# A change to a kernel

A Trainium2 kernel in raw Bass. Each change is traced through the code before it is run; then its result is given, and at the end why.

## The inputs

From the reference program:

~~~python
D_MODEL = 1024
BATCH = 1
SEQ = 256
DEPTH = 1
LRU_WIDTH = 1024
LRU_HEADS = 16
LRU_HEAD_DIM = LRU_WIDTH // LRU_HEADS
LRU_CONV = 4
LRU_C = 8.0
HYENA_WIDTH = 1024
HYENA_ORDER = 2
HYENA_CONV = 3
FILTER_EMB = 33
FILTER_BANDS = (FILTER_EMB - 1) // 2
FILTER_HIDDEN = 64
DECAY_FAST = 0.3
DECAY_SLOW = 1.5
DECAY_TARGET = 1e-2
N_BRANCHES = 2
IN_COLS = 2 * LRU_WIDTH + (HYENA_ORDER + 1) * HYENA_WIDTH + N_BRANCHES * D_MODEL
N_EXPERTS = 16
CAPACITY_FACTOR = 2
D_FF_EXPERT = 2 * D_MODEL
EPS = 1e-6
DEPTH_2 = 2
CHUNK = 64
N_MEM = 256
HEAD_DIM = 64
A_HEADS = 6
A_WIDTH = A_HEADS * HEAD_DIM
A_DECAY_LORA = 32
A_ICLR_LORA = 32
A_VRES_LORA = 32
A_GATE_LORA = 64
A_GN_EPS = 64e-5
A_PROJ = 3 * A_WIDTH + A_DECAY_LORA + A_ICLR_LORA + A_GATE_LORA
B_HEADS = 6
B_WIDTH = B_HEADS * HEAD_DIM
B_PREV_CHUNKS = 8
B_BAND = (B_PREV_CHUNKS + 1) * CHUNK
REL_MAX = 256
N_REL = CHUNK - 1 + REL_MAX + 1
C_GROUPS = 4
C_GROUP_DIM = 64
C_WIDTH = C_GROUPS * C_GROUP_DIM
X_HEADS = 4
def setup_inputs(seed=0):
    out = dict(first_inputs(seed))
    for name, value in second_inputs(seed + 1).items():
        if name != "x":
            out[name + "_2"] = value
    return out
def setup_inputs(seed=0):
    import zlib
    import numpy as np
    out = dict(_drawn_inputs(seed))
    spreads = {}
    factors = {'g_mix': 3.905,
     'lru_b_r': 8.0,
     'lru_b_i': 8.0,
     'conv_b_b': 8.0,
     'filt_b1': 5.806,
     'filt_b2': 2.816,
     'filt_freq': 8.0,
     'g_ffn': 3.399,
     'g_final': 4.459,
     'a_k_k_2': 8.0,
     'a_gn_b_2': 6.207,
     'b_q_gain_2': 5.756,
     'b_k_gain_2': 5.164,
     'norm_cross_2': 4.269,
     'norm_mem_2': 2.908,
     'x_q_gain_2': 4.378,
     'x_k_gain_2': 4.433}
    for name, (base, spread) in spreads.items():
        noise = np.random.default_rng([zlib.crc32(name.encode()), seed]).standard_normal(out[name].shape)
        drawn = base * np.exp(spread * noise) if base else spread * noise
        out[name] = __import__('jax').numpy.asarray(drawn.astype(out[name].dtype))
    for name, factor in factors.items():
        out[name] = (out[name] * factor).astype(out[name].dtype)
    return out
~~~

## The kernel

This version passes the check below. Parts that the changes do not touch are left out, as marked.

~~~python
import math
from contextlib import ExitStack
import numpy as np
import concourse.bass as bass
from concourse import mybir
F32 = mybir.dt.float32
F32R = mybir.dt.float32r
ALU = mybir.AluOpType
ACT = mybir.ActivationFunctionType
AXX = mybir.AxisListType.X
P = 128
T = 256
TT = T // P
D = 1024
KD = D // P
SLOT = 2048
RING = 4
EXPERTS, CAP, FE = 16, 32, 2048
EPS = 1e-6
LAYERS = 2
FF = 2816
FSTEPS = FF // 256
AW = 384
HP = AW // P
NPB = 21
# ... lines 26 to 31 left out
    cols, at = {}, 0
# ... lines 33 to 47 left out
    cols, at = {}, 0
# ... lines 49 to 75 left out
    for half in range(2):
# ... lines 77 to 90 left out
    tt = np.linspace(0.0, 1.0, T, dtype=f4)[:, None]
# ... lines 92 to 94 left out
    lo, hi = math.log(1e-2) / 1.5, math.log(1e-2) / 0.3
# ... lines 96 to 99 left out
    for part, first, count in (("a_x", 0, 4), ("hy_v", 8, 4), ("hy_x1", 12, 4), ("hy_x2", 16, 4),
                               ("a_gate", 4, 4), ("gates", 20, 8)):
# ... lines 102 to 105 left out
    after = []
    def ffn(l, which):
        for f in range(FSTEPS + 1):
            if f < FSTEPS:
                after.append(((which, l, "gate", f), f, f"{which}_wi", (l, f)))
                after.append(((which, l, "up", f), f, f"{which}_wi", (l, FSTEPS + f)))
            if f:
                after.append(((which, l, "down", f - 1), f - 1, f"{which}_wo", (l, f - 1)))
# ... lines 114 to 125 left out
        self.banks, self.sems, self.reader, self.count, self.at = banks, sems, [], [], {}
        seen = {"act": 0, "dve": 0, None: 0}
        for g, (key, reader) in enumerate(plan):
# ... lines 129 to 133 left out
    def bank(self, key):
        return self.banks[self.at[key] % 4]
    def was_read(self, eng, key):
        g = self.at[key]
        eng.wait_ge(self.sems[self.reader[g]], self.count[g])
    def claim(self, pe, key):
        g = self.at[key]
        assert g == self.next, (key, g, self.next)
        self.next += 1
        if g >= 4 and self.reader[g - 4]:
            pe.wait_ge(self.sems[self.reader[g - 4]], self.count[g - 4])
        return self.banks[g % 4]
# ... lines 146 to 152 left out
    def ffn(l, which):
        for f in range(FSTEPS):
            plan.append(((which, l, "gate", f), "act"))
            plan.append(((which, l, "up", f), "dve"))
# ... lines 157 to 172 left out
        for kind in range(2):
# ... lines 174 to 178 left out
        for tt in range(TT):
# ... lines 180 to 185 left out
        for half in range(2):
# ... lines 187 to 193 left out
    for tt in range(TT):
# ... lines 195 to 224 left out
        for kind in range(3):
# ... lines 226 to 231 left out
        for tt in range(TT):
# ... lines 233 to 267 left out
def program(nc, A, out):
    ctx = ExitStack()
    with ctx:
# ... lines 271 to 277 left out
        def S(name):
            if name not in sems:
                sems[name] = ctx.enter_context(nc.semaphore(name))
            return sems[name]
        PCOL, npc = param_columns()
        CCOL, ncc = constant_columns()
        par = sb("par", [P, npc])
        con = sb("con", [P, ncc])
        ring = [sb(f"ring{i}", [P, SLOT]) for i in range(RING)]
        x = sb("x", [P, KD, T])
        sq = sb("sq", [P, KD, T])
        rstd = sb("rstd", [P, T])
        tiny = sb("tiny", [P, 64])
        v_first = sb("v_first", [P, HP, T])
# ... lines 292 to 298 left out
        psd = [ctx.enter_context(nc.psum_tensor(f"psd{i}", [P, 512], F32)) for i in range(4)]
# ... lines 300 to 307 left out
        def pc(name, i=0, lo=0, hi=P):
            return par[lo:hi, PCOL[name] + i:PCOL[name] + i + 1]
        def cst(name, n):
            return con[:, CCOL[name]:CCOL[name] + n]
        ident, ones, bones = cst("ident", P), cst("ones", P), cst("bones", P)
        eps_col = con[:, CCOL["eps"]:CCOL["eps"] + 1]
        gneps_col = con[:, CCOL["gneps"]:CCOL["gneps"] + 1]
        plan, MOE, after = stream_plan()
# ... lines 316 to 322 left out
        slots_done = S("slots_done")
        x_done = S("small_done")
        d_read = {"act": S("dense_read_act"), "dve": S("dense_read_dve")}
        x_read = {"act": S("small_read_act"), "dve": S("small_read_dve")}
        DB = Banks(dense_plan(), psd, d_read)
        XB = Banks(small_plan(), psx, x_read)
        def slot_of(key):
            return SN[key if key in SN else (key, key[3])]
        def d_ready(eng, key):
            eng.wait_ge(slots_done, slot_of(key) + 1)
            return DB.bank(key)
        def x_ready(eng, *key):
            eng.wait_ge(x_done, XB.at[key] + 1)
            return XB.bank(key)
        half_slot = {SN[(("mix_in", l), 10)] for l in range(LAYERS)}
        class Cutter:
            def __init__(self, eng, cut):
                self.eng, self.cut, self.next = eng, cut, 0
            def upto(self, n):
                while self.next < len(dense_slots) and dense_slots[self.next] <= n:
                    j = self.next
                    if j >= 2:
                        self.eng.wait_ge(slots_done, dense_slots[j - 2] + 1)
                    self.cut(j, dense_slots[j])
                    self.next += 1
# ... lines 348 to 351 left out
        def prime(cutter, key):
            cutter.upto(dense_slots[dense_at[slot_of(key)] + 1])
        def m2(bank):
            return bank[:, :].rearrange("p (m t) -> p m t", m=2)
        def tri(bank, n=P):
# ... lines 357 to 361 left out
        def x_made(eng, part, l, i):
            if part == "g_final":
                eng.wait_ge(h_ready, 4 * NORMS.index(part) + i + 1)
# ... lines 365 to 393 left out
        ycat, pb, ts = at(0, 8, T), at(8, NPB, T), at(29, 10, T)
        al, rt, be, kt = at(39, HP, T), at(42, HP, T), at(45, HP, T), at(48, HP, T)
# ... lines 396 to 398 left out
        MATS = {n: [at(63 + 1.5 * (2 * i + p), HP, P) for p in range(2)] for i, n in enumerate(
            ("A", "AT", "Aoff", "BT", "CT", "DT", "Q", "P2", "P2T", "P4", "P4T"))}
        e1, e2, e3, kk, aa, gg, yy = (pb[:, 0:3, :], pb[:, 3:6, :], pb[:, 6:9, :], pb[:, 9:12, :],
                                      pb[:, 12:15, :], pb[:, 15:18, :], pb[:, 18:21, :])
        MT, y0T, RT = hx_at(0, 4, HP, P), hx_at(6, HP, P), hx_at(14, HP, P)
# ... lines 404 to 407 left out
        lo = ts[:, 9, :]
        rbias, prob = at(63, 6, 384), at(72, 6, 384)
        probT = at(81, 6, 3, P)
        up, wa, wb = at(45, 2, 16 + T), at(48, 2, 16 + T), at(51, 2, 16 + T)
# ... lines 412 to 415 left out
        vdn, vup, vtmp = at(92.5, HP, 32), at(93, AW, parts=32), at(94.5, T, parts=32)
# ... lines 417 to 420 left out
        def _(pe):
            def done(ins):
                ins.then_inc(x_done, 1)
# ... lines 424 to 427 left out
                return [w[j % 2][:, :].rearrange(f"p ({name} c) -> p {name} c", **kw) for w in (w_hi, w_lo)]
            def three(o, w, a, start, stop, **kw):
# ... lines 430 to 443 stand in the diff
                w = cut(slot_of(key), k=KD)
                for m in range(tiles):
                    for k in range(KD):
                        if g is not None and m == 0 and k % 2 == 0:
                            pe.wait_ge(h_ready, 4 * NORMS.index(g) + k // 2 + 1)
                        c = slice(m * P, (m + 1) * P)
# ... lines 450 to 456 stand in the diff
                        dense((which, l, "up", f))
                    e = f - 1
                    if f:
                        if e == 0:
                            acc = [m2(XB.claim(pe, (which, l, i))) for i in range(4)]
                        w = cut(SN[((which, l, "down", e), e)], i=2)
                        pe.wait_ge(S("fa_cut"), (2 * l + (which == "ffn2")) * FSTEPS + e + 1)
                        def down(i, dt):
                            c = slice(dt * P, (dt + 1) * P)
                            return three(acc[dt // 2][:, dt % 2, :], [v[:, i, c] for v in w],
                                         [v[:, e % 2, i, :] for v in (fa_hi, fa_lo)],
                                         e == 0 and i == 0 and dt % 2 == 0, e == FSTEPS - 1 and i == 1,
                                         skip_group_check=True)
                        if e < FSTEPS - 1:
# ... lines 471 to 484 stand in the diff
            for i in range(4):
                dense(("a_x", i), g="g_mix" if i == 0 else None)
            def conv_turn(part, i):
                DB.was_read(pe, ("hy_" + part, i))
# ... lines 489 to 534 left out
            for n in range(2):
# ... lines 536 to 564 left out
                for i in range(4):
                    b = XB.claim(pe, ("inv", n, i))
                    if n == 0:
                        tt, half = i // 2, i % 2
# ... lines 569 to 576 left out
                    done(mm)
            pe.wait_ge(S("z_cut"), 1)
# ... lines 579 to 587 stand in the diff
                for k in range(KD):
                    if tt == 0 and k % 2 == 0:
                        pe.wait_ge(h_ready, 4 * NORMS.index("g_ffn") + k // 2 + 1)
# ... lines 591 to 635 left out
            with pe.Fori(0, EXPERTS) as e:
                pe.wait_ge(S("xs_ready"), e + 1)
                for s in range(16):
# ... lines 639 to 644 left out
                    mm.then_inc(slots_done, 1)
# ... lines 646 to 650 left out
                for s in range(0, 8, 2):
# ... lines 652 to 654 left out
                    for half in range(2):
                        for j in range(4):
                            n, kt_ = MOE + 16 + s + j // 2, 2 * s + j
                            mm = pe.matmul(psd[2 + half][32 * j:32 * j + 32, :],
                                           actT[:, kt_ % 4, 32 * (kt_ // 4):32 * (kt_ // 4) + 32],
                                           down_rows(n)[:, j % 2, half * 512:(half + 1) * 512], start=(s == 0), stop=(s == 6),
                                           skip_group_check=True)
                            if half == 1 and j >= 2:
                                mm.then_inc(slots_done, 1)
                pe.wait_ge(S("ye_ready"), 2 * e + 2)
                for k in range(KD):
                    pe.matmul(acc[k // 2][:, k % 2, :], ye[:, k // 4, (k % 4) * P:(k % 4 + 1) * P],
                                   PT[:, bass.ds(e, 1), :].rearrange("p a t -> p (a t)"), start=False, stop=False,
                                   skip_group_check=True)
# ... lines 669 to 677 stand in the diff
                b = XB.claim(pe, ("qk_norm", l, 0))
                for q in range(HP):
                    for it in range(TT):
                        mm = pe.matmul(b[:, 4 * q + it:4 * q + it + 3:2], sq[:, q, it * P:(it + 1) * P],
# ... lines 682 to 689 left out
                key = (("mix_in", l), 10)
# ... lines 691 to 696 left out
                mm.then_inc(slots_done, 1)
# ... lines 698 to 710 left out
                for hd in range(6):
                    pe.wait_ge(S("prob"), 6 * l + hd + 1)
# ... lines 713 to 728 left out
                pe.wait_ge(S("pooled"), l + 1)
                pe.wait_ge(S(f"att_in{l}"), 32)
                for m in range(2):
                    mm = pe.matmul(b[:, m, :], poolw[:, m, :], up[:, m, 16:16 + T], start=True, stop=True)
                done(mm)
                pe.wait_ge(S("kk_sq"), l + 1)
                for i in range(2):
                    b = m2(XB.claim(pe, ("kk_norm", l, i)))
# ... lines 737 to 745 stand in the diff
                            c = (2 * i + m) * P
                            mm = pe.matmul(b[:, m, :], lora_up[r:r + n, c:c + P], lo[r:r + n, :], start=True, stop=True)
                        done(mm)
                if l:
# ... lines 750 to 753 left out
                    XB.was_read(pe, ("vdown", l))
                    for i in range(2):
                        b = m2(XB.claim(pe, ("vup", l, i)))
                        for m in range(2 if i == 0 else 1):
# ... lines 758 to 767 stand in the diff
                        done(mm)
                    def mats(name, body, n=P, wait=()):
# ... lines 770 to 785 left out
                    def after(*names):
                        return [lambda p, x=x_: XB.was_read(pe, (x, l, tt, p)) for x_ in names]
# ... lines 788 to 793 stand in the diff
                    mats("P2T", prod("A", "AT"))
                    mats("Q2", prod("P2", "Q"), wait=after("P2"))
# ... lines 796 to 874 left out
                for i in range(4):
# ... lines 876 to 891 left out
                    mm.then_inc(slots_done, 1)
# ... lines 893 to 920 left out
                for hd in range(4):
                    b = m2(XB.claim(pe, ("xatt", l, hd)))
                    XB.was_read(pe, ("xprob_tr", l, hd))
                    for c in range(2):
                        for mt in range(2):
                            mm = pe.matmul(b[:, c, :], xv[:, mt, (2 * hd + c) * P:(2 * hd + c + 1) * P],
# ... lines 927 to 936 stand in the diff
                ins.then_inc(x_read["act"], 1)
            def copy(o, i):
# ... lines 939 to 945 left out
            def cut_act(src, hi, ready=None):
# ... lines 947 to 951 left out
                copy(hi, src).then_inc(S("act_hi_cut"), 1)
            ffn_pieces = [0]
# ... lines 954 to 962 stand in the diff
                if q and part != "g_final":
                    act.wait_ge(h_ready, 4 * q)
                for i in range(4):
                    if each:
                        each(i)
                    if part:
                        x_made(act, part, l, i)
                    act.activation(sq[:, 2 * i:2 * i + 2, :], src[:, 2 * i:2 * i + 2, :],
                                   ACT.Square).then_inc(sq_ready, 1)
                if between:
                    between()
                b = x_ready(act, "norm", g)
                read(act.activation(rstd[:, :], b[:, 0:T], ACT.Sqrt, bias=eps_col, scale=1.0 / D))
                if before_cut:
                    before_cut()
                if hi is not None:
                    cut_acts(h, hi, mid=mid)
            def ffn(which, l):
                for f in range(FSTEPS):
                    cut_ahead(cutter, (which, l, "gate", f))
                    b = d_ready(act, (which, l, "gate", f))
                    if f > 1:
                        DB.was_read(act, (which, l, "up", f - 2))
                    act.activation(sg[:, f % 2, :, :], m2(b), ACT.Silu).then_inc(d_read["act"], 1)
                    cut_ahead(cutter, (which, l, "up", f))
                    if f > 1:
                        act.wait_ge(slots_done, SN[((which, l, "down", f - 2), f - 2)] + 1)
                    ffn_pieces[0] += 1
                    cut_act(fa[:, f % 2, :, :], fa_hi[:, f % 2, :, :],
# ... lines 992 to 998 stand in the diff
            for part, dst in (("v", v_tok), ("x1", x1_tok)):
                for i in range(4):
                    cut_ahead(cutter, ("hy_" + part, i))
                    b = x_ready(act, "hy_tr", part, i)
                    read(copy(dst[:, :, i * 256:(i + 1) * 256], b[:, :].rearrange("p (t c) -> p t c", t=TT)))
# ... lines 1004 to 1006 left out
            def lru(d, first, second):
                if d:
                    act.wait_ge(S("lru_scan"), 1)
                for kind, (dst, bias) in enumerate(((lr, "lru_b_r"), (li, "lru_b_i"))):
                    for i in range(4):
                        b = m2(x_ready(act, "lru", d, kind, i))
                        for m in range(2):
                            c = 2 * i + m
                            ins = act.activation(dst[:, c, :], b[:, m, :], ACT.Sigmoid, bias=pc(bias, 8 * d + c))
# ... lines 1016 to 1026 left out
                act.activation(le[:, :, :], le[:, :, :], ACT.Sqrt, bias=1.0).then_inc(S("lru_mult"), 1)
            def gates(i):
                cut_ahead(cutter, ("gates", i))
                b = d_ready(act, ("gates", i))
                act.activation(gs[:, 2 * i:2 * i + 2, :], m2(b), ACT.Sigmoid).then_inc(d_read["act"], 1)
# ... lines 1032 to 1042 left out
            for i in range(2):
                cut_ahead(cutter, ("w_a_out", 2 * i))
                act.wait_ge(S("filt_red"), i + 1)
                act.activation(sq[0:64, 1 + i, :], sq[0:64, 1 + i, :], ACT.Sin).then_inc(S("filt_sin"), 1)
# ... lines 1047 to 1072 left out
            with act.Fori(0, EXPERTS) as e:
                act.wait_ge(slots_done, 24 * e + MOE + 8)
# ... lines 1075 to 1077 left out
                act.wait_ge(slots_done, 24 * e + MOE + 24)
                copy(ye[:, 0, :], psd[2][:, :]).then_inc(S("ye_ready"), 1)
            norm("g_final", "moe_acc", hi=None)
            for l in range(LAYERS):
# ... lines 1082 to 1089 left out
                for i in range(11):
                    cut_ahead(cutter, (("mix_in", l), i))
                    b, m = m2(d_ready(act, (("mix_in", l), i))), 2 if i < 10 else 1
                    if 5 <= i < 8:
                        act.activation(sq[:, 2 * i - 10:2 * i - 8, :], b, ACT.Square).then_inc(S("qk_sq"), 1)
                    copy(pb[:, 2 * i:2 * i + m, :], b[:, 0:m, :]).then_inc(d_read["act"], 1)
                    if i == 8:
                        b = x_ready(act, "qk_norm", l, 0)
                        read(act.activation(rq, b[:, 0:12], ACT.Sqrt, bias=eps_col, scale=1.0 / 64))
                        for n in range(2):
                            b = m2(x_ready(act, "qk_norm", l, 1 + n))
                            read(act.activation(rs3[:, 2 * n:2 + n, :], b[:, 0:2 - n, :], ACT.Sqrt, bias=eps_col,
                                                scale=1.0 / 64))
# ... lines 1103 to 1105 left out
                for hd in range(6):
                    act.wait_ge(S("score_max"), 6 * l + hd + 1)
                    for it, (lo_, hi_) in enumerate(((0, P), (P, AW))):
                        act.activation(prob[:, hd, lo_:hi_], prob[:, hd, lo_:hi_], ACT.Exp,
                                       bias=tiny[:, 2 * hd + it:2 * hd + it + 1],
                                       accum_out=tiny[:, 12 + 2 * hd + it:13 + 2 * hd + it])
                    act.drain().then_inc(S("score_exp"), 1)
# ... lines 1113 to 1119 left out
                for m in range(2):
                    ins = act.activation(ycat[:, 6 + m, :], b[:, m, :], ACT.Copy, scale=pc(f"c_pool_scale{l}", m))
# ... lines 1122 to 1133 stand in the diff
                        for m in range(2 if i == 0 else 1):
                            j = 2 * i + m
                            ins = copy(dst[:, j, :], b[:, m, :]) if bias is None else act.activation(
                                dst[:, j, :], b[:, m, :], ACT.Sigmoid, bias=pc(f"{bias}{l}", j))
                        read(ins)
                if l:
                    b = x_ready(act, "vdown", l)
                    read(copy(vtmp, b[0:32, 0:T]))
                    for i in range(2):
# ... lines 1143 to 1155 stand in the diff
                    b = tri(x_ready(act, "rw_tr", l, tt, "k"))
                    for c in range(4):
                        ins = act.activation(km[:, :, c, :], b, ACT.Copy,
                                             scale=con[:, CCOL["chunk"] + c:CCOL["chunk"] + c + 1])
                    read(ins)
# ... lines 1161 to 1172 left out
                act.activation(sq[:, 0:3, :], yy, ACT.Square).then_inc(S("yc_sq"), 1)
# ... lines 1174 to 1182 left out
                def evict(part, i, dst, squares):
# ... lines 1184 to 1187 left out
                    copy(dst, b).then_inc(d_read["act"], 1)
# ... lines 1189 to 1219 left out
        def _(dve):
            def read(ins):
                ins.then_inc(x_read["dve"], 1)
            def dread(ins):
                ins.then_inc(d_read["dve"], 1)
            def tt_(o, a, b, op):
                return dve.tensor_tensor(o, a, b, op)
            def cut_weights(j, n):
                dve.wait_ge(hi_cut, j + 1)
                words = KD * P if n in half_slot else SLOT
                tt_(w_lo[j % 2][:, 0:words], ring[n % RING][:, 0:words], w_hi[j % 2][:, 0:words].bitcast(F32),
                    ALU.subtract).then_inc(lo_cut, 1)
# ... lines 1232 to 1244 left out
            def norm(g, dst=None, src=None, halves_=(h_hi, h_lo), before_cut=None, mid=None):
                src = x if src is None else src
                XB.was_read(dve, ("norm", g))
                dve.reciprocal(rstd[:, :], rstd[:, :])
                dve.drain()
                dst = h if dst is None else dst
# ... lines 1251 to 1258 stand in the diff
                                                           in1=rstd[:, :], op0=ALU.mult, op1=ALU.mult)
                        ins.then_inc(S("act_made") if halves_ else h_ready, 1)
# ... lines 1261 to 1266 stand in the diff
                    cut_ahead(cutter, (which, l, "up", f))
                    b = m2(d_ready(dve, (which, l, "up", f)))
                    DB.was_read(dve, (which, l, "gate", f))
                    dread(tt_(fa[:, f % 2, :, :], b, sg[:, f % 2, :, :], ALU.mult))
                    if f > 1:
                        dve.wait_ge(slots_done, SN[((which, l, "down", f - 2), f - 2)] + 1)
                    cut_act(fa[:, f % 2, :, :], fa_hi[:, f % 2, :, :], fa_lo[:, f % 2, :, :]).then_inc(S("fa_cut"), 1)
                for i in range(4):
                    b = m2(x_ready(dve, which, l, i))
                    read(dve.scalar_tensor_tensor(out=x[:, 2 * i:2 * i + 2, :], in0=b, scalar=0.5,
                                                  in1=x[:, 2 * i:2 * i + 2, :], op0=ALU.mult, op1=ALU.add))
# ... lines 1278 to 1280 left out
            t0, t1, t2, t3 = (tiny[:, i:i + 16] for i in (0, 16, 32, 48))
            dve.tensor_scalar(t0, lam, -1.0, None, ALU.mult)
# ... lines 1283 to 1289 stand in the diff
            dve.reciprocal(t2, t2)
            dve.drain()
# ... lines 1292 to 1498 left out
            with dve.Fori(0, EXPERTS) as e:
                dve.wait_ge(slots_done, 24 * e + (MOE - 8))
                dve.tensor_copy(xs, xe[:, :, bass.ds(e * CAP, CAP)]).then_inc(S("xs_ready"), 1)
                dve.wait_ge(slots_done, 24 * e + MOE + 16)
                dve.wait_ge(S("sg_e"), e + 1)
                tt_(act_e, psd[1][:, :], sg_e, ALU.mult).then_inc(S("act_e"), 1)
                dve.wait_ge(slots_done, 24 * e + MOE + 24)
# ... lines 1506 to 1510 left out
            for l in range(LAYERS):
                first = ("ffn1", l, "gate", 0)
# ... lines 1513 to 1515 left out
                first = (("mix_in", l), 0)
# ... lines 1517 to 1528 left out
                for j in range(HP):
                    dve.scalar_tensor_tensor(out=pb[:, 13 + j, :], in0=pb[:, 13 + j, :], scalar=gain,
                                             in1=rs3[:, j, :], op0=ALU.mult, op1=ALU.mult)
# ... lines 1532 to 1537 stand in the diff
                        pr = prob[:, hd, lo_:hi_]
# ... lines 1539 to 1576 stand in the diff
                dve.drain()
                for j in range(10):
                    dve.scalar_tensor_tensor(out=ts[:, j, 1:T], in0=pb[:, j, 0:T - 1], scalar=mu[:, j:j + 1],
                                             in1=ts[:, j, 1:T], op0=ALU.mult, op1=ALU.add)
                dve.drain()
                r_, k_, v_ = ts[:, 0:3, :], ts[:, 3:6, :], ts[:, 6:9, :]
# ... lines 1583 to 1624 stand in the diff
                    b = tri(x_ready(dve, "rw_tr", l, tt, "b"))
                    for c in range(4):
                        ins = dve.tensor_scalar(bm[:, :, c, :], b, con[:, CCOL["chunk"] + c:CCOL["chunk"] + c + 1],
                                                None, ALU.mult)
                    read(ins)
                    def mask(name):
                        return cst(name, P).unsqueeze(1).broadcast_to([P, HP, P])
                    for name, kinds in (("A", (("Aoff", "off32"), ("A", "low16"))), ("AT", (("AT", "up16"),)),
                                        ("BT", (("BT", "up32"),)), ("CT", (("CT", "upi32"),)),
                                        ("DT", (("DT", "upi32"),))):
                        for p in range(2):
# ... lines 1636 to 1640 left out
                            for dst, mk in kinds:
                                ins = tt_(MATS[dst][p], b, mask(mk), ALU.mult)
                            read(ins)
                    for name in ("Q2", "Q4", "Q8", "Q32"):
                        dve.drain()
# ... lines 1646 to 1651 stand in the diff
                            ins = tt_(MT[rows[p], :, q, rows[p]],
                                      b[rows[p], 0:T].rearrange("p (c n) -> p c n", c=4),
                                      ident[rows[p], rows[p]].unsqueeze(1).broadcast_to([64, 4, 64]), ALU.add)
                        read(ins)
                        ends = e1[:, q, tt * P + CH - 1:(tt + 1) * P:CH]
# ... lines 1657 to 1763 left out
        def _(pool):
            def load(dst, src, flag):
                pool.dma_start(dst, src).then_inc(S(flag), 16)
# ... lines 1767 to 1782 left out
            for l in range(LAYERS):
                DB.was_read(pool, ("ffn1", l, "gate", 0))
                load(rbias[:, :, :], A["rel_bias"][l].rearrange("p (h n) -> p h n", h=6), f"att_in{l}")
                load(poolw[:, :, :], A["pool_w"][l].rearrange("p (m n) -> p m n", m=2), f"att_in{l}")
                load(lora_up, A["lora_up"][l], f"lora_in{l}")
# ... lines 1788 to 1793 stand in the diff
        def _(sp):
            def slot(n, src, words=SLOT):
                if n >= RING:
                    sp.wait_ge(lo_cut, n - RING + 1)
                sp.dma_start(ring[n % RING][:, 0:words], src).then_inc(land[n % RING], 16)
            sp.dma_start(x[:, :, :], A["xT"].rearrange("(k p) t -> p k t", p=P)).then_inc(S("x_in"), 16)
            sp.dma_start(con[:, :], A["consts"]).then_inc(S("con_in"), 16)
# ... lines 1801 to 1803 left out
            with sp.Fori(0, EXPERTS) as e:
                for s in range(24):
                    n = MOE + s
                    sp.wait_ge(slots_done, 24 * e + (n - RING + 1))
                    if s < 16:
                        src = A["w_gate" if s < 8 else "w_up"][bass.ds(8 * e + s % 8, 1), :, :]
                        src = src.rearrange("a p c -> (a p) c")
                        dst = ring[n % RING][:, :]
                    else:
                        src = A["w_down"][bass.ds(8 * e + s - 16, 1), :, :, :].rearrange("a i p c -> p (a i) c")
                        dst = ring[n % RING][:, :].rearrange("p (i c) -> p i c", i=2)
                    sp.dma_start(dst, src).then_inc(land[n % RING], 16)
            for m, (_, _, name, (l, i)) in enumerate(after):
                n = AFTER + m
                if m < RING:
                    sp.wait_ge(slots_done, n - RING + 1)
# ... lines 1820 to 1828 left out
                sp.dma_start(dst, src).then_inc(land[n % RING], 16)
# ... lines 1830 to 1832 left out
def kernel(**inputs):
# ... lines 1834 to 1859 left out
    for half in range(2):
        for kind, name in enumerate(("lru_w_r", "lru_w_i")):
# ... lines 1862 to 1871 left out
        "w_o": tiles(a["w_o"][0]),
# ... lines 1873 to 1888 left out
    for which in ("ffn1", "ffn2"):
# ... lines 1890 to 1894 left out
    for name, v in feed.items():
        arrays[f"in_{name}"] = np.ascontiguousarray(v)
        A[name] = nc.dram_tensor(f"in_{name}", v.shape, F32, kind="ExternalInput").ap()
# ... lines 1898 to 1901 left out
~~~

## The check

Each version is built for the chip and then run in the instruction-level simulator with its race detector on. The run must end, and the outputs must be finite and agree with the reference within bounds. A version can fail by a data race, a semaphore race, a deadlock, NaN or inf, wrong values, a read of memory that it has not written, or a refusal by the build. The simulator fills memory that was never written with NaN and refuses most reads of bytes that still belong to an earlier tile.

## Change 1, to the kernel above

~~~diff
--- before.py
+++ after.py
@@ -430,14 +430,22 @@
                 for i, (u, v) in enumerate(((0, 0), (0, 1), (1, 0))):
                     mm = pe.matmul(o, w[u], a[v], start=start and i == 0, stop=stop and i == 2, **kw)
                 return mm
-            def norm(g):
+            def norm(g, first=0, last=4):
                 q = NORMS.index(g)
-                b = XB.claim(pe, ("norm", g))
-                for k in range(KD):
+                b = XB.bank(("norm", g)) if first else XB.claim(pe, ("norm", g))
+                for k in range(2 * first, 2 * last):
                     if k % 2 == 0:
                         pe.wait_ge(sq_ready, 4 * q + k // 2 + 1)
-                    mm = pe.matmul(b[:, 0:T], ones, sq[:, k, :], start=(k == 0), stop=(k == KD - 1))
-                done(mm)
+                    mm = pe.matmul(b[:, 0:T], ones, sq[:, k, :], start=(k == 0), stop=(k == KD - 1),
+                                   skip_group_check=True)
+                if last == 4:
+                    done(mm)
+            def then_norm(key, g):
+                for i in range(4):
+                    dense((key, i))
+                    if i > 1:
+                        norm(g, i - 2, i - 1)
+                norm(g, 2)
             act_halves = (h_hi, h_lo)
             def dense(key, rhs=act_halves, g=None, tiles=2):
                 b = m2(DB.claim(pe, key))
@@ -450,7 +458,7 @@
                         mm = three(b[:, m, :], [v[:, k, c] for v in w], [v[:, k, :] for v in rhs],
                                    k == 0, k == KD - 1)
                 mm.then_inc(slots_done, 1)
-            def ffn(which, l):
+            def ffn(which, l, g):
                 for f in range(FSTEPS + 1):
                     if f < FSTEPS:
                         dense((which, l, "gate", f), g=f"norm_{which}{l}" if f == 0 else None)
@@ -471,14 +479,18 @@
                             for i in range(2):
                                 for dt in range(KD):
                                     mm = down(i, dt)
+                            mm.then_inc(slots_done, 1)
                         else:
                             for dt in range(KD):
                                 for i in range(2):
                                     mm = down(i, dt)
-                                if dt in (1, 3, 5):
+                                if dt % 2:
                                     done(mm)
-                        mm.then_inc(slots_done, 1)
-                pe.drain().then_inc(x_done, 1)
+                                if g and dt in (3, 5):
+                                    norm(g, dt // 2 - 1, dt // 2)
+                            if g:
+                                norm(g, 2)
+                            pe.drain().then_inc(slots_done, 1)
             pe.wait_ge(S("par_in"), 16)
             pe.wait_ge(S("con_in"), 16)
             norm("g_mix")
@@ -579,9 +591,7 @@
             for i in range(4):
                 dense(("w_b_out", i))
             pe.wait_ge(S("merged"), 1)
-            for i in range(4):
-                dense(("w_o", i))
-            norm("g_ffn")
+            then_norm("w_o", "g_ffn")
             b = XB.claim(pe, ("router",))
             pe.wait_ge(S("wr_in"), 16)
             for tt in range(TT):
@@ -669,9 +679,9 @@
             pe.drain().then_inc(x_done, 4)
             norm("g_final")
             for l in range(LAYERS):
-                norm(f"norm_ffn1{l}")
-                ffn("ffn1", l)
-                norm(f"norm_mix{l}")
+                if l == 0:
+                    norm(f"norm_ffn1{l}")
+                ffn("ffn1", l, f"norm_mix{l}")
                 for i in range(9):
                     dense((("mix_in", l), i), g=f"norm_mix{l}" if i == 0 else None)
                 pe.wait_ge(S("qk_sq"), 3 * l + 3)
@@ -737,9 +747,9 @@
                     for m in range(2 if i == 0 else 1):
                         mm = pe.matmul(b[:, m, :], bones, sq[:, 2 * i + m, :], start=True, stop=True)
                     done(mm)
-                pe.wait_ge(S("lora_act"), l + 1)
                 pe.wait_ge(S(f"lora_in{l}"), 16 * (3 if l else 1))
                 for kind, (r, n) in enumerate(((0, 32), (32, 32), (64, 64))):
+                    pe.wait_ge(S("lora_act"), 2 * l + 1 + (kind == 2))
                     for i in range(2):
                         b = m2(XB.claim(pe, ("lora", l, kind, i)))
                         for m in range(2 if i == 0 else 1):
@@ -758,10 +768,14 @@
                             c = (2 * i + m) * P
                             mm = pe.matmul(b[:, m, :], vup[:, c:c + P], vtmp, start=True, stop=True)
                         done(mm)
-                pe.wait_ge(S("rw_scaled"), l + 1)
                 for tt in range(TT):
                     tok = slice(tt * P, (tt + 1) * P)
                     for xk_, src in (("a", al), ("b", be), ("k", kt), ("v", ts[:, 6:9, :])):
+                        if tt == 0:
+                            if xk_ == "v":
+                                pe.wait_ge(S("v_made"), l + 1)
+                            else:
+                                pe.wait_ge(S("rw_scaled"), 4 * l + "abk".index(xk_) + 1)
                         b = XB.claim(pe, ("rw_tr", l, tt, xk_))
                         for q in range(HP):
                             mm = pe.transpose(tri(b)[:, q, :], src[:, q, tok], ident)
@@ -788,6 +802,7 @@
                     mats("A", pair(al, be))
                     mats("AT", pair(be, al))
                     mats("BT", pair(kt, al))
+                    pe.wait_ge(S("rw_scaled"), 4 * l + 4)
                     mats("CT", pair(be, rt))
                     mats("DT", pair(kt, rt))
                     mats("P2", prod("AT", "A"), wait=after("A", "AT"))
@@ -927,10 +942,8 @@
                                            xpT[:, hd, mt, :], start=(mt == 0), stop=(mt == 1))
                     done(mm)
                 pe.wait_ge(S("xo_cut"), l + 1)
-                for i in range(4):
-                    dense((("x_o", l), i))
-                norm(f"norm_ffn2{l}")
-                ffn("ffn2", l)
+                then_norm(("x_o", l), f"norm_ffn2{l}")
+                ffn("ffn2", l, f"norm_ffn1{l + 1}" if l < LAYERS - 1 else None)
         @block.scalar
         def _(act):
             def read(ins):
@@ -954,9 +967,9 @@
             def cut_acts(src, hi, pieces_=range(4), mid=None):
                 for i in pieces_:
                     two = slice(2 * i, 2 * i + 2)
-                    if mid and i == 2:
-                        mid()
                     cut_act(src[:, two, :], hi[:, two, :])
+                if mid:
+                    mid()
             def norm(g, part=None, l=None, src=None, hi=h_hi, each=None, between=None, before_cut=None, mid=None):
                 q = NORMS.index(g)
                 src = x if src is None else src
@@ -992,7 +1005,7 @@
                             lambda: DB.was_read(act, (which, l, "up", f)))
             act.wait_ge(S("x_in"), 16)
             act.wait_ge(S("con_in"), 16)
-            norm("g_mix", before_cut=lambda: prime(cutter, ("a_x", 0)))
+            norm("g_mix", before_cut=lambda: cutter.upto(0), mid=lambda: prime(cutter, ("a_x", 0)))
             act.wait_ge(S("lam_abs"), 1)
             act.activation(tiny[:, 16:32], tiny[:, 0:16], ACT.Exp, scale=-1.0).then_inc(S("lam_exp"), 1)
             cut_ahead(cutter, ("a_x", 3))
@@ -1122,12 +1135,11 @@
                 read(ins)
                 act.wait_ge(S("kk_raw"), l + 1)
                 act.activation(sq[:, 0:3, :], kk, ACT.Square).then_inc(S("kk_sq"), 1)
-                act.activation(lo[0:32, :], lo[0:32, :], ACT.Tanh)
-                act.activation(lo[64:128, :], lo[64:128, :], ACT.Sigmoid)
-                act.drain().then_inc(S("lora_act"), 1)
+                act.activation(lo[0:32, :], lo[0:32, :], ACT.Tanh).then_inc(S("lora_act"), 1)
                 for i in range(2):
                     b, m = m2(x_ready(act, "kk_norm", l, i)), 2 - i
                     read(act.activation(al[:, 2 * i:2 * i + m, :], b[:, 0:m, :], ACT.Sqrt))
+                act.activation(lo[64:128, :], lo[64:128, :], ACT.Sigmoid).then_inc(S("lora_act"), 1)
                 for kind, (dst, bias) in enumerate(((rt, "a_w0"), (aa, "a_a0"), (gg, None))):
                     for i in range(2):
                         b = m2(x_ready(act, "lora", l, kind, i))
@@ -1143,13 +1155,13 @@
                         b = m2(x_ready(act, "vup", l, i))
                         for m in range(2 if i == 0 else 1):
                             j = 2 * i + m
-                            ins = act.activation(be[:, j, :], b[:, m, :], ACT.Sigmoid, bias=pc("a_v0", j))
+                            ins = act.activation(yy[:, j, :], b[:, m, :], ACT.Sigmoid, bias=pc("a_v0", j))
                         read(ins)
                 act.wait_ge(S("decays"), l + 1)
-                act.activation(e1, kt[:, :, :], ACT.Exp)
-                act.activation(e2, kt[:, :, :], ACT.Exp, scale=-1.0)
-                act.activation(e3, be[:, :, :], ACT.Exp)
-                act.drain().then_inc(S("decay_exp"), 1)
+                rate = math.exp(-0.5)
+                act.activation(e3, be[:, :, :], ACT.Exp, scale=-rate).then_inc(S("decay_exp"), 1)
+                act.activation(e2, kt[:, :, :], ACT.Exp, scale=rate).then_inc(S("decay_exp"), 1)
+                act.activation(e1, kt[:, :, :], ACT.Exp, scale=-rate).then_inc(S("decay_exp"), 1)
                 for tt in range(TT):
                     b = tri(x_ready(act, "rw_tr", l, tt, "a"))
                     read(copy(ab[:, :, 0:64], b.rearrange("p q (h n) -> p (q h) n", h=2)))
@@ -1251,8 +1263,6 @@
                 if before_cut:
                     before_cut()
                 for i in range(5):
-                    if mid and i == 2:
-                        mid()
                     if i < 4:
                         for k in (2 * i, 2 * i + 1):
                             ins = dve.scalar_tensor_tensor(out=dst[:, k, :], in0=src[:, k, :], scalar=pc(g, k),
@@ -1261,6 +1271,8 @@
                     if i and halves_:
                         two = slice(2 * i - 2, 2 * i)
                         cut_act(dst[:, two, :], *(v[:, two, :] for v in halves_)).then_inc(h_ready, 1)
+                if mid:
+                    mid()
             def ffn(which, l):
                 for f in range(FSTEPS):
                     cut_ahead(cutter, (which, l, "gate", f))
@@ -1283,7 +1295,7 @@
             dve.drain()
             tt_(t0, t0, lam, ALU.max)
             dve.drain().then_inc(S("lam_abs"), 1)
-            norm("g_mix", before_cut=lambda: prime(cutter, ("a_x", 0)))
+            norm("g_mix", before_cut=lambda: cutter.upto(0), mid=lambda: prime(cutter, ("a_x", 0)))
             dve.wait_ge(S("lam_exp"), 1)
             dve.tensor_scalar(t2, t1, 2.0, None, ALU.add)
             dve.drain()
@@ -1532,6 +1544,14 @@
                 dve.drain().then_inc(S("qk_ready"), 1)
                 cut_ahead(cutter, (("mix_in", l), 10))
                 dve.wait_ge(S(f"att_in{l}"), 32)
+                def normalise(hd):
+                    dve.wait_ge(S("score_exp"), 6 * l + hd + 1)
+                    dve.reciprocal(tiny[:, 40 + 2 * hd:42 + 2 * hd], tiny[:, 12 + 2 * hd:14 + 2 * hd])
+                    dve.drain()
+                    for it, (lo_, hi_) in enumerate(((0, P), (P, AW))):
+                        j = 40 + 2 * hd + it
+                        dve.tensor_scalar(prob[:, hd, lo_:hi_], prob[:, hd, lo_:hi_], tiny[:, j:j + 1], None, ALU.mult)
+                    dve.drain().then_inc(S("prob"), 1)
                 for hd in range(6):
                     for it, (lo_, hi_) in enumerate(((0, P), (P, AW))):
                         b = x_ready(dve, "score", l, hd, it)
@@ -1539,38 +1559,18 @@
                         read(dve.scalar_tensor_tensor(out=pr, in0=b[:, 0:hi_ - lo_],
                                                       scalar=rq[:, 2 * hd + it:2 * hd + it + 1],
                                                       in1=rbias[:, hd, lo_:hi_], op0=ALU.mult, op1=ALU.add))
-                        dve.drain()
-                        dve.tensor_reduce(tiny[:, 24 + 2 * hd + it:25 + 2 * hd + it], pr, AXX, ALU.max)
+                    dve.drain()
+                    for it, (lo_, hi_) in enumerate(((0, P), (P, AW))):
+                        dve.tensor_reduce(tiny[:, 24 + 2 * hd + it:25 + 2 * hd + it], prob[:, hd, lo_:hi_], AXX, ALU.max)
                     dve.drain()
                     dve.tensor_scalar(tiny[:, 2 * hd:2 * hd + 2], tiny[:, 24 + 2 * hd:26 + 2 * hd], -1.0, None, ALU.mult)
                     dve.drain().then_inc(S("score_max"), 1)
-                dve.memset(up[:, :, 0:16], 0.0)
-                dve.tensor_copy(up[:, :, 16:16 + T], pb[:, 19:21, :])
-                dve.drain()
-                src, start = up, 0
-                for step, dst in ((1, wa), (2, wb), (4, wa), (8, wb)):
-                    start += step
-                    tt_(dst[:, :, start:], src[:, :, start:], src[:, :, start - step:16 + T - step], ALU.add)
-                    dve.drain()
-                    tile, half = ((0, 0), (0, 1), (1, 0), (1, 1))[int(math.log2(step))]
-                    r = slice(64 * half, 64 * half + 64)
-                    inv_n = con[r, CCOL["invcnt"] + tile * T:CCOL["invcnt"] + (tile + 1) * T]
-                    tt_(sq[r, 6 + tile, :], dst[r, tile, 16:16 + T], inv_n, ALU.mult)
-                    src = dst
-                dve.drain()
-                tt_(up[:, :, 16:16 + T], sq[:, 6:8, :], up[:, :, 16:16 + T], ALU.subtract)
-                dve.drain().then_inc(S("pooled"), 1)
-                for hd in range(6):
-                    dve.wait_ge(S("score_exp"), 6 * l + hd + 1)
-                    dve.reciprocal(tiny[:, 40 + 2 * hd:42 + 2 * hd], tiny[:, 12 + 2 * hd:14 + 2 * hd])
-                    dve.drain()
-                    for it, (lo_, hi_) in enumerate(((0, P), (P, AW))):
-                        j = 40 + 2 * hd + it
-                        dve.tensor_scalar(prob[:, hd, lo_:hi_], prob[:, hd, lo_:hi_], tiny[:, j:j + 1], None, ALU.mult)
-                    dve.drain().then_inc(S("prob"), 1)
+                    if hd > 1:
+                        normalise(hd - 2)
+                normalise(4)
+                normalise(5)
                 mu = par[:, PCOL[f"a_mu{l}"]:PCOL[f"a_mu{l}"] + 10]
                 dve.tensor_scalar(tiny[:, 0:10], mu, -1.0, 1.0, ALU.mult, ALU.add)
-                dve.memset(MT, 0.0)
                 dve.drain()
                 for j in range(10):
                     dve.tensor_scalar(ts[:, j, :], pb[:, j, :], tiny[:, j:j + 1], None, ALU.mult)
@@ -1583,42 +1583,31 @@
                 for j in range(HP):
                     dve.tensor_scalar(kk[:, j, :], k_[:, j, :], pc(f"a_k_k{l}", j), None, ALU.mult)
                 dve.drain().then_inc(S("kk_raw"), 1)
+                XB.was_read(dve, ("kk_norm", l, 1))
+                dve.tensor_scalar(al[:, :, :], al[:, :, :], 1e-12, None, ALU.max)
+                dve.drain()
+                dve.reciprocal(al[:, :, :], al[:, :, :])
+                dve.drain()
+                tt_(kk, kk, al[:, :, :], ALU.mult)
                 XB.was_read(dve, ("lora", l, 0, 1))
-                dve.tensor_scalar(rt[:, :, :], rt[:, :, :], -math.exp(-0.5), None, ALU.mult)
-                dve.drain()
                 for j in range(HP):
                     dve.tensor_tensor_scan(kt[:, j, :], cst("reset", T), rt[:, j, :], 0.0, ALU.mult, ALU.add)
-                if l:
-                    XB.was_read(dve, ("vup", l, 1))
-                    tt_(v_first[:, :, :], v_first[:, :, :], v_, ALU.subtract)
-                    dve.drain()
-                    tt_(v_first[:, :, :], v_first[:, :, :], be[:, :, :], ALU.mult)
-                    dve.drain()
-                    tt_(v_, v_, v_first[:, :, :], ALU.add)
-                else:
-                    dve.tensor_copy(v_first[:, :, :], v_)
                 dve.drain()
                 tt_(be[:, :, :], kt[:, :, :], rt[:, :, :], ALU.subtract)
                 dve.drain().then_inc(S("decays"), 1)
                 XB.was_read(dve, ("lora", l, 2, 1))
-                XB.was_read(dve, ("kk_norm", l, 1))
-                dve.tensor_scalar(al[:, :, :], al[:, :, :], 1e-12, None, ALU.max)
                 for j in range(HP):
                     dve.tensor_scalar(rt[:, j, :], aa[:, j, :], -1.0, pc(f"a_k_a{l}", j), ALU.add, ALU.mult)
                 dve.drain()
-                dve.reciprocal(al[:, :, :], al[:, :, :])
                 dve.scalar_tensor_tensor(out=k_, in0=rt[:, :, :], scalar=1.0, in1=k_, op0=ALU.add, op1=ALU.mult)
-                dve.drain()
-                tt_(kk, kk, al[:, :, :], ALU.mult)
-                dve.wait_ge(S("decay_exp"), l + 1)
-                dve.drain()
-                dve.scalar_tensor_tensor(out=al[:, :, :], in0=kk, scalar=-1.0, in1=e3, op0=ALU.mult, op1=ALU.mult)
-                tt_(be[:, :, :], kk, aa, ALU.mult)
-                tt_(rt[:, :, :], r_, e1, ALU.mult)
-                tt_(kt[:, :, :], k_, e2, ALU.mult)
-                dve.drain()
-                tt_(be[:, :, :], be[:, :, :], e2, ALU.mult)
-                dve.drain().then_inc(S("rw_scaled"), 1)
+                tt_(aa, kk, aa, ALU.mult)
+                dve.wait_ge(S("decay_exp"), 3 * l + 1)
+                dve.scalar_tensor_tensor(out=al[:, :, :], in0=kk, scalar=-1.0, in1=e3, op0=ALU.mult,
+                                         op1=ALU.mult).then_inc(S("rw_scaled"), 1)
+                dve.drain()
+                dve.wait_ge(S("decay_exp"), 3 * l + 3)
+                for dst, a_, b_ in ((be, aa, e2), (kt, k_, e2), (rt, r_, e1)):
+                    tt_(dst[:, :, :], a_, b_, ALU.mult).then_inc(S("rw_scaled"), 1)
                 rows = [slice(64 * p, 64 * p + 64) for p in range(2)]
                 for tt in range(TT):
                     tok = slice(tt * P, (tt + 1) * P)
@@ -1646,6 +1635,8 @@
                         for p in range(2):
                             b = tri(x_ready(dve, name, l, tt, p))
                             read(tt_(MATS["Q"][p], b, MATS["Q"][p], ALU.add))
+                    if tt == 0:
+                        dve.wait_ge(S("mt_zero"), l + 1)
                     for q in range(HP):
                         b = x_ready(dve, "M", l, tt, q)
                         for p in range(2):
@@ -1788,6 +1779,38 @@
                 if l:
                     load(vdn[:, :, :], A["a_v_down"].rearrange("(q p) n -> p q n", p=P), f"lora_in{l}")
                     load(vup, A["a_v_up"], f"lora_in{l}")
+                DB.was_read(pool, (("mix_in", l), 10))
+                pool.memset(up[:, :, 0:16], 0.0)
+                pool.tensor_copy(up[:, :, 16:16 + T], pb[:, 19:21, :])
+                pool.drain()
+                src, start = up, 0
+                for step, dst in ((1, wa), (2, wb), (4, wa), (8, wb)):
+                    start += step
+                    pool.tensor_tensor(dst[:, :, start:], src[:, :, start:], src[:, :, start - step:16 + T - step], ALU.add)
+                    pool.drain()
+                    tile, half = ((0, 0), (0, 1), (1, 0), (1, 1))[int(math.log2(step))]
+                    r = slice(64 * half, 64 * half + 64)
+                    inv_n = con[r, CCOL["invcnt"] + tile * T:CCOL["invcnt"] + (tile + 1) * T]
+                    pool.tensor_tensor(sq[r, 6 + tile, :], dst[r, tile, 16:16 + T], inv_n, ALU.mult)
+                    pool.drain()
+                    src = dst
+                pool.drain()
+                pool.tensor_tensor(up[:, :, 16:16 + T], sq[:, 6:8, :], up[:, :, 16:16 + T], ALU.subtract)
+                pool.drain().then_inc(S("pooled"), 1)
+                pool.memset(MT, 0.0)
+                pool.drain().then_inc(S("mt_zero"), 1)
+                v_, vf = ts[:, 6:9, :], v_first[:, :, :]
+                pool.wait_ge(S("kk_raw"), l + 1)
+                if l:
+                    XB.was_read(pool, ("vup", l, 1))
+                    pool.tensor_tensor(vf, vf, v_, ALU.subtract)
+                    pool.drain()
+                    pool.tensor_tensor(vf, vf, yy, ALU.mult)
+                    pool.drain()
+                    pool.tensor_tensor(v_, v_, vf, ALU.add)
+                else:
+                    pool.tensor_copy(vf, v_)
+                pool.drain().then_inc(S("v_made"), 1)
                 XB.was_read(pool, ("RY", l, 1, HP - 1))
                 load(memT[:, :, :], A["memT"].rearrange("(k p) t -> p k t", p=P), "mem_in")
         @block.sync
~~~

### Trace

1. Hunks in order.
 - PE `norm` takes `first, last`; `then_norm` is new.
 - PE `ffn` takes `g`: x_done incs at every odd dt, norm pieces inside the last down step, slots_done on the final drain.
 - `w_o` and `x_o` use `then_norm`; PE `norm_ffn1` stays only for l=0.
 - `lora_act` now counts 2 per layer, `rw_scaled` 4, `decay_exp` 3; `v_made` and `mt_zero` are new.
 - ACT: `mid` moves to the end of `cut_acts`; g_mix cuts slot 0 first; the Sigmoid on `lo` moves; the vup result goes to `yy`; the Exps carry the rate.
 - DVE: `mid` moves; softmax is normalised two heads behind; pooling, the MT memset and the v mix leave; the decay algebra is reordered.
 - Pool: pooling on `up, wa, wb, sq[6:8]`, MT memset, v mix.

2. Do the x_done counts hold in `ffn`? Before: dt 1, 3, 5 and a drain, four incs. Now dt 1, 3, 5, 7, four incs, and the norm's `done(mm)` comes after dt=7 since `norm(g, 2)` follows the loop. slots_done for e<10 is on `mm`, and for e=10 on `pe.drain()`: one per slot. The counts are intact.

3. Can PE stick at dt=3? `norm(g,0,1)` claims the bank of (which,l,0), since four accumulators fill four banks and norm is the next plan entry. It waits for the DVE read of accumulator 0, which needs only the `done` at dt=1. Then sq_ready 4q+1 needs ACT's square of x tiles 0:2, which needs that same DVE read. At dt=5, piece 1 needs accumulator 1, done at dt=3. Pieces 2 and 3 need dt=5 and dt=7, both issued before `norm(g,2)`. No cycle here, provided `x_made` waits piece by piece; its body is partly left out.

4. Does a weight cut wait on the now later slots_done of the last down slot L? The cut of L+1 waits for L-1. The cut of L+2 waits for L, whose inc follows `norm(g,2)`. ACT's norm runs `between` and `before_cut` after the four squares, so PE can finish the norm meanwhile. DVE's accumulator reads stand inside its `ffn`, before its norm. The ACT call lines 1082-1089 are left out. On the printed lines it progresses.

5. Does a bank get restarted wrongly? The norm matmuls start with k==0 only, in accumulator 0's bank, already evacuated. The Trainium skill's page "PSUM — Partial Sum Buffer" says `first_mm` clears only the bank and quadrants it writes; the open accumulators sit in other banks. Sound.

6. `then_norm`: dense 0, 1, 2, piece 0, dense 3, piece 1, pieces 2 and 3. Piece 0 needs x from dense 0 only. ACT's later cuts wait for slots_done two entries back, and every dense inc is on PE before the norm pieces that follow it. No other XB claim falls between, so `assert g == self.next` holds. For l=1 the norm_ffn1 pieces come from ffn2 of l=0, the same place in the plan.

7. g_mix: `cutter.upto(0)` cuts slot 0 with j=0 and no wait; ACT and DVE both do it before their halves. `prime` then cuts slot 1, also j<2. DVE waits hi_cut 1, which ACT gives before `cut_acts`. Closed.

8. `lora_act`: kinds 0 and 1 wait 2l+1 (Tanh), kind 2 waits 2l+2 (Sigmoid). For l=1 these are 3, 3, 4. Kind 1 reads lo[32:64], written by DVE before kk_raw, which ACT waited for before the Tanh. ACT's kk_norm reads before the Sigmoid need only PE matmuls issued before lora. No deadlock.

9. Decays: rt is the sigmoid s and kt its running sum. Old: kt = -rate*sum, e1=exp(kt), e2=exp(-kt). New: e1=exp(-rate*kt), e2=exp(+rate*kt), e3=exp(-rate*be) with be=kt-rt. Equal values. DVE overwrites rt only after be's drain; ACT reads kt and be only. `al` waits 3l+1; be, kt, rt wait 3l+3, after all three Exps. The final be = (kk*aa)*e2 reads `aa` after a drain. kk is divided by al after clamp, drain, reciprocal, drain.

10. `rw_scaled`: al 4l+1, be 4l+2, kt 4l+3, rt 4l+4. PE waits index("a","b","k")+1, and CT and DT, which use rt, stand after `4 * l + 4`. A, AT and BT use al, be, kt. Right.

11. Softmax: `normalise(hd-2)` waits score_exp 6l+hd-1, given by ACT without PE. Heads 0..3 are inside the loop, 4 and 5 after it. Columns 0:12, 12:24, 24:36 and 40:52 of tiny are disjoint. `mu` overwrites tiny[:,0:10] after score_exp of head 5. The reduction has a drain before it and one before the negation.

12. Pool pooling: pb[19:21] comes from mix_in 9 and 10; `DB.was_read(pool, mix_in 10)` covers both, as ACT counts in order. `up` at 45..47.1 lies on be and `wa` at 48..50.1 on kt. DVE writes kt and be only after ACT read ("lora", l, 0, 1), and PE issued that matmul after waiting `pooled` and after the pool matmul that reads up. Ordered. sq[6:8] is clear of ACT's sq[0:6] and sq[0:3]; the earlier norm's reads precede mix_in 10 on PE. Windows: starts 1, 3, 7, 15 with reads from 0, 1, 3, 7, all written. Pool drains after each step, covering the core-to-core staleness that the skill's "GPSIMD Engine Reference" warns of. All operands are SBUF, so no PSUM rule is broken.

13. Could Pool's earlier start hit rs3, rq or another buffer at 45..53 or in MT's range while DVE still reads it? The old DVE order protected those reads. The placements of rs3 and rq are in left-out lines, so no fault can be shown; this remains open.

14. v mix: Pool waits kk_raw, so ts is final, and for l=1 the vup read, so yy is written and PE's vdown matmul has read v_. yy = pb[18:21]: Pool's own read of pb[19:21] precedes `pooled`, then PE, vup and ACT. PE waits `v_made` before transposing v, and the later DVE readers of v follow rw_tr. l=0 copies into v_first first, so it is written before l=1 reads it.

15. MT: `mt_zero` l+1 precedes the first DVE write into MT; tt=1 overwrites the same diagonal blocks. The previous layer's readers precede this layer's mix_in. Pool's own waits ahead of a layer's `v_made` are met by PE work that does not need that `v_made`, so no cycle.

16. Weighing: every printed wait and count closes. The riskiest new access is Pool's write of up, wa and wb during the scores. Against be and kt it is closed by `pe.wait_ge(S("pooled"), l + 1)` ahead of lora; against unseen placements it stays open, which would show as a data race. The second risk is a hidden cut ahead of the squares, a deadlock. The forecast is a pass.

Verdict before the run: it passes the check (chance of passing: 75 in 100).

### Result

The version passed the check.

## Why change 1 passed

A near version failed with a data race:

~~~text
RaceCondition: Serialization hazard (Pool instruction with Q7 core 0 reading SBUF partitions 64-79 then Pool instruction with Q7 core 4 reading SBUF partitions 64-79): the earlier instruction is Pool instruction #24 and engine Pool is only synchronized with Pool instructions through #23 when the current instruction issues; two Q7 cores both reading, or both writing, the same 16 SBUF partitions at the same time can corrupt data and hang the Pool engine (seen on trn2 hardware). Make the Pool engine wait for the earlier instruction's completion before it issues the current one.
Earlier instruction:
[cut]
~~~

From that version to this one:

~~~diff
--- before.py
+++ after.py
@@ -1793,4 +1793,5 @@
                     inv_n = con[r, CCOL["invcnt"] + tile * T:CCOL["invcnt"] + (tile + 1) * T]
                     pool.tensor_tensor(sq[r, 6 + tile, :], dst[r, tile, 16:16 + T], inv_n, ALU.mult)
+                    pool.drain()
                     src = dst
                 pool.drain()
~~~

The riskiest place is the pooling moved from DVE to Pool, because it mixes start partitions. With `half` 1 the multiply uses `r = slice(64, 128)`. Q7 cores are counted from the operand's start partition (a settled fact), so core 0 serves partitions 64-79. The next trip's add on `dst[:, :, start:]` starts at partition 0, where core 4 serves 64-79.

The halves run 0, 1, 0, 1. At step 2 the multiply starts at 64, and the full-height add of step 4 follows. The `pool.drain()` before `src = dst` separates them. At step 8 the multiply is also at 64, but the drain after the loop would cover it anyway. The drain after each add separates the full-height add from the half-height multiply.

The near version lacked only the drain after the multiply. Its message names core 0 and then core 4, both reading partitions 64-79. That pair is likely the step 2 multiply and the step 4 add, since the instructions themselves are cut. Both read `wb`, so no data dependence is needed. The rule, two cores on the same 16 partitions, comes from the message. The Trainium skill's "GPSIMD Engine Reference" gives the neighbouring facts that cores run ahead independently and need a completion wait. In the old kernel this work ran on DVE, so no Q7 core took part.

The trace in hindsight. The forecast was right. Step 12 came nearest: it credited the drains, but only with "covering the core-to-core staleness". It never compared start partitions 0 and 64, so the read-against-read hazard that the added drain prevents went unnamed. The pass was reached without its main reason.

One clause is too wide: step 14 says that after `kk_raw` "ts is final", but DVE still writes `k_` in ts[:, 3:6, :] and ACT still writes `lo` in ts[:, 9, :]. The v part, which Pool uses, has had its last DVE write by then, so the conclusion about v stands.

Step 4 rested on left-out ACT call lines and step 3 on the partly omitted `x_made`. Step 13 left open the placement of `rs3` and `rq`. Steps 14 and 15 assumed unseen later readers of v and MT. The result settles these in the simulator: no deadlock in the ACT order and no race on those buffers was reported. Nothing was run on a chip.

To carry over. When work moves to Pool, compare the start partitions of neighbouring Pool instructions, even where both only read, and find a completion wait between any two that give the same 16 partitions to different Q7 cores.
